# A change to a kernel

A Trainium2 kernel in raw Bass. Each change is traced through the code before it is run; then its result is given, and at the end why.

## The inputs

From the reference program:

~~~python
D_MODEL = 1024
BATCH = 1
SEQ = 256
DEPTH = 2
GRID_W = 64
CTX_LEN = 256
HEAD_DIM = 64
BRANCH_WIDTH = D_MODEL // 2
N_BRANCH = 4
DIFF_HEADS = BRANCH_WIDTH // (2 * HEAD_DIM)
NA_HEADS = BRANCH_WIDTH // HEAD_DIM
NA_KH = 8
NA_KW = 16
GQA_Q_HEADS = BRANCH_WIDTH // HEAD_DIM
GQA_KV_HEADS = 2
SWA_Q_HEADS = BRANCH_WIDTH // HEAD_DIM
SWA_KV_HEADS = 2
SWA_WINDOW = 128
Q_BLOCK = 128
D_FF = ((8 * D_MODEL // 3 + 255) // 256) * 256
FFN_RES_WEIGHT = 0.5
ROPE_THETA = 10000.0
NORM_EPS = 1e-6
N_MOD = 9
kernel_name = "hybrid_gated_branch_dit_block"
_drawn_inputs = setup_inputs
def setup_inputs(seed: int = 0) -> dict:
    key = jax.random.key(seed)
    ks = jax.random.split(key, 20)
    _, in_width = _segments()
    f32 = jnp.float32
    def w(k, shape, fan_in, mult=1.0):
        return jax.random.normal(k, shape, f32) * (mult * fan_in ** -0.5)
    def gain(k, shape):
        return 1.0 + 0.05 * jax.random.normal(k, shape, f32)
    return {
        "x": jax.random.normal(ks[0], (BATCH, SEQ, D_MODEL), f32),
        "c": jax.random.normal(ks[1], (BATCH, D_MODEL), f32),
        "ctx": jax.random.normal(ks[2], (BATCH, CTX_LEN, D_MODEL), f32),
        "c_ctx": jax.random.normal(ks[3], (D_MODEL,), f32),
        "w_mod": w(ks[4], (DEPTH, D_MODEL, N_MOD * D_MODEL), D_MODEL, 0.5),
        "b_mod": 0.02 * jax.random.normal(ks[5], (DEPTH, N_MOD * D_MODEL), f32),
        "norm_gain": gain(ks[6], (DEPTH, 6, D_MODEL)),
        "ffn_w_gate": w(ks[7], (DEPTH, 2, D_MODEL, D_FF), D_MODEL),
        "ffn_w_up": w(ks[8], (DEPTH, 2, D_MODEL, D_FF), D_MODEL),
        "ffn_w_down": w(ks[9], (DEPTH, 2, D_FF, D_MODEL), D_FF),
        "w_in": w(ks[10], (DEPTH, D_MODEL, in_width), D_MODEL),
        "w_branch": w(ks[11], (DEPTH, N_BRANCH, BRANCH_WIDTH, D_MODEL), BRANCH_WIDTH),
        "w_out": w(ks[12], (DEPTH, D_MODEL, D_MODEL), D_MODEL),
        "diff_lambda": 0.1 * jax.random.normal(ks[13], (DEPTH, 4, HEAD_DIM), f32),
        "diff_subln": gain(ks[14], (DEPTH, 2 * HEAD_DIM)),
        "na_bias": 0.1 * jax.random.normal(ks[15], (DEPTH, NA_HEADS, 2 * NA_KH - 1, 2 * NA_KW - 1), f32),
        "qk_norm": gain(ks[16], (DEPTH, 2, HEAD_DIM)),
        "sink": 0.5 * jax.random.normal(ks[17], (DEPTH, SWA_Q_HEADS), f32),
    }
def setup_inputs(seed=0):
    import zlib
    import numpy as np
    out = dict(_drawn_inputs(seed))
    spreads = {}
    factors = {'diff_lambda': 4.549,
     'diff_subln': 2.866,
     'na_bias': 32.311,
     'qk_norm': 8.0,
     'sink': 63.607}
    for name, (base, spread) in spreads.items():
        noise = np.random.default_rng([zlib.crc32(name.encode()), seed]).standard_normal(out[name].shape)
        drawn = base * np.exp(spread * noise) if base else spread * noise
        out[name] = jnp.asarray(drawn.astype(out[name].dtype))
    for name, factor in factors.items():
        out[name] = (out[name] * factor).astype(out[name].dtype)
    return out
~~~

## The kernel

This version passes the check below. Parts that the changes do not touch are left out, as marked.

~~~python
import math
from contextlib import ExitStack
import numpy as np
import concourse.bass as bass
from concourse import mybir
F32 = mybir.dt.float32
F32R = mybir.dt.float32r
ALU = mybir.AluOpType
ACT = mybir.ActivationFunctionType
AX = mybir.AxisListType
P = 128
D = 1024
DEPTH = 2
S_X = 256
S_C = 256
S_ALL = S_X + S_C
GRID_W = 64
HD = 64
KT = D // P
BW = D // 2
BT = BW // P
# ... lines 22 to 59 left out
    at, after = MOD_FIRST * KT, {}
# ... lines 61 to 76 left out
    at, starts = 0, {}
# ... lines 78 to 86 left out
        self.sem, self.base = sem, base
    def at(self, k):
        return self.base + k
# ... lines 90 to 92 left out
    def new(self, name, total):
        if name not in self.sems:
            self.sems[name] = self.ctx.enter_context(self.nc.semaphore(name))
            self.counts[name] = 0
        s = Signal(self.sems[name], self.counts[name])
        self.counts[name] += total
        return s
def past(k):
    return not isinstance(k, int) or k > 0
# ... lines 102 to 104 left out
def build(nc, tokens, small, cond, weights, mods, na_rows, h_kept, c_kept, out, stop=None):
    STARTS, N_UNITS = unit_starts()
    WIDTHS = [DOWN_K[u % 4] if name.startswith("down") else 8 for layer in range(DEPTH) for name, count in layer_units(layer) for u in range(count)]
    with ExitStack() as ctx:
# ... lines 109 to 113 left out
        KB = 1024
        at = 0
# ... lines 116 to 148 left out
        proj = place("proj", [12, S_ALL], F32, big - 16 * KB)
        at_mix = big + 8 * KB
        q_high = place("q_high", [BT, S_ALL], F32R, at_mix)
        q_low = place("q_low", [BT, S_ALL], F32R, at_mix + 8 * KB)
        q_all = place("q_all", [BT, S_ALL], F32, at_mix)
        k_all = place("k_all", [BT, S_ALL], F32, at_mix + 16 * KB)
# ... lines 155 to 160 left out
        prob = place("prob", [2, 2, S_ALL], F32, at_mix + 64 * KB)
        gate = place("gate", [KT, S_ALL], F32, at_mix + 72 * KB)
# ... lines 163 to 170 left out
        ps = ctx.enter_context(nc.psum_tensor("ps", [P, 8, 512], F32))
# ... lines 172 to 182 left out
        signals = Signals(nc, ctx)
# ... lines 184 to 213 left out
        def split_high(act, n):
            s, width = n % SLOTS, WIDTHS[n]
            act.wait_ge(landed[s].sem, (n // SLOTS + 1) * 16)
            act.activation(w_high[:, s, 0:width], raw[s][:, 0:width], ACT.Copy).then_inc(high_made.sem, 1)
        def split_low(dve, n):
            s, width = n % SLOTS, WIDTHS[n]
            dve.wait_ge(high_made.sem, n + 1)
            dve.tensor_tensor(w_low[s][:, 0:width], raw[s][:, 0:width],
                              w_high[:, s, 0:width], ALU.subtract).then_inc(low_made.sem, 1)
        def product_high(pe, n, n0, outs, x_high, x_low, first=True, before=None):
# ... lines 224 to 231 left out
        def product_low(pe, n, n0, outs, x_high, last=True):
# ... lines 233 to 238 left out
        def product(pe, n, n0, outs, x_high, x_low, first=True, last=True, before=None):
# ... lines 240 to 257 left out
        def mod_copy(act, g):
# ... lines 259 to 261 left out
            act.activation(mod_row[:, :], ps[:, mod_bank(g), 0:MOD_COLS], ACT.Copy).then_inc(mod_copied.sem, 1)
# ... lines 263 to 270 left out
        def mod_add(dve, g):
            dve.wait_ge(mod_turned.sem, g + 1)
            tiles = slice(KT * MOD_ORDER[g], KT * (MOD_ORDER[g] + 1))
            dve.tensor_tensor(mod[:, tiles].rearrange("p (j c) s -> p c j s", c=2), ps[:, 5, 0:2 * KT].rearrange("p (c j s) -> p c j s", c=2, s=2),
                              b_mod[:, tiles].rearrange("p (j c) s -> p c j s", c=2), ALU.add).then_inc(mod_added.sem, 1)
        def mod_tile(dve, q):
# ... lines 277 to 283 left out
            for s in range(2):
                done = dve.tensor_tensor_reduce(out=ps[:, 4 + 2 * s:6 + 2 * s].rearrange("p a b -> p (a b)"), in0=mod_raw[i % MOD_SLOTS][:, :], in1=c_all[:, s],
                                                scale=1.0, scalar=b_mod[:, tile, s:s + 1], op0=ALU.mult, op1=ALU.add,
# ... lines 287 to 304 left out
        class Modulation(Stage):
# ... lines 306 to 323 left out
            def scalar(self, act):
# ... lines 325 to 331 left out
                for l in range(DEPTH):
                    act.wait_ge(self.lam_steps.sem, self.lam_steps.at(5 * l + 3))
                    act.activation(lam[:, l, 2:4], lam[:, l, 0:2], ACT.Exp).then_inc(self.lam_exp.sem, 1)
# ... lines 335 to 339 left out
            def vector(self, dve):
                dve.wait_ge(loaded.sem, loaded.at(48))
                st = self.lam_steps
                for l in range(DEPTH):
# ... lines 344 to 346 left out
                    dve.tensor_tensor(prod, dl[:, :, 0], dl[:, :, 1], ALU.mult).then_inc(st.sem, 1)
                    dve.wait_ge(st.sem, st.at(5 * l + 1))
                    dve.tensor_reduce(lam[:, l, 0:2], prod, AX.X, ALU.add).then_inc(st.sem, 1)
                    dve.tensor_scalar(lam[:, l, 6:7], smv("subln", l, DEPTH), 1.0 - lam_init, None, ALU.mult).then_inc(st.sem, 1)
                    dve.wait_ge(self.lam_exp.sem, self.lam_exp.at(l + 1))
                    dve.tensor_tensor(lam[:, l, 4:5], lam[:, l, 3:4], lam[:, l, 2:3], ALU.subtract).then_inc(st.sem, 1)
                    dve.wait_ge(st.sem, st.at(5 * l + 4))
                    dve.tensor_scalar(lam[:, l, 5:6], lam[:, l, 4:5], -lam_init, None, ALU.add).then_inc(st.sem, 1)
# ... lines 355 to 363 left out
        def root(act, of, into, steps, scale):
            act.activation(into, of, ACT.Ln, scale=scale, bias=eps[:, 0:1]).then_inc(steps.sem, 1)
            act.wait_ge(steps.sem, steps.at(1))
            act.activation(into, into, ACT.Exp, scale=-0.5).then_inc(steps.sem, 1)
        class Norm(Stage):
# ... lines 369 to 393 left out
            def sums(self, pe):
# ... lines 395 to 414 left out
            def scalar(self, act):
# ... lines 416 to 425 left out
                for k in range(KT):
# ... lines 427 to 434 left out
                    act.activation(u_high[:, k, 0:T], sq[:, k % 2, 0:T], ACT.Copy).then_inc(self.high.sem, 1)
            def vector(self, dve):
# ... lines 437 to 443 left out
                def scale_y(k):
                    dve.tensor_tensor(y[:, k, 0:T], y[:, k, 0:T], r, ALU.mult).then_inc(self.y_scaled.sem, 1)
                def add_y(k):
                    dve.wait_ge(self.y_scaled.sem, self.y_scaled.at(k + 1))
                    dve.tensor_tensor(h[:, k, 0:T], h[:, k, 0:T], y[:, k, 0:T], ALU.add).then_inc(self.h_ready.sem, 1)
                def low(k):
                    dve.wait_ge(self.high.sem, self.high.at(k + 1))
                    dve.tensor_tensor(u_low[:, k, 0:T], sq[:, k % 2, 0:T], u_high[:, k, 0:T], ALU.subtract).then_inc(self.ready.sem, 1)
                if self.result:
                    dve.wait_ge(self.y_root.sem, self.y_root.at(2))
                    dve.wait_ge(self.summed.sem, self.summed.at(2))
                    dve.tensor_tensor(ssq[:, 0:T], ps[:, 2, 0:T], r, ALU.mult).then_inc(steps.sem, 1)
# ... lines 456 to 458 left out
                    dve.scalar_tensor_tensor(out=ssq[:, 0:T], in0=ps[:, 3, 0:T], scalar=2.0, in1=ssq[:, 0:T],
                                             op0=ALU.mult, op1=ALU.add).then_inc(steps.sem, 1)
                    dve.wait_ge(steps.sem, steps.at(2))
                    dve.tensor_tensor(ssq[:, 0:T], ssq[:, 0:T], r, ALU.mult).then_inc(steps.sem, 1)
                    dve.wait_ge(steps.sem, steps.at(3))
                    dve.tensor_tensor(power[:, 0:T], power[:, 0:T], ssq[:, 0:T], ALU.add).then_inc(steps.sem, 1)
# ... lines 465 to 471 left out
                for k in range(KT):
# ... lines 473 to 476 left out
                    dve.tensor_tensor(tmp[:, k % 2, 0:T], h[:, k, 0:T], R, ALU.mult).then_inc(self.scaled.sem, 1)
# ... lines 478 to 496 left out
        class Hidden(Stage):
# ... lines 498 to 549 left out
            def gated(self, dve, i, f, n):
# ... lines 551 to 555 left out
                dve.tensor_tensor(hid[:, f, 0:T], silu_g[:, f, 0:T], ps[:, 2 * f + 1, 0:T], ALU.mult).then_inc(self.steps.sem, 1)
# ... lines 557 to 561 left out
                dve.tensor_tensor(dst_l, hid[:, f, 0:T], dst_h, ALU.subtract).then_inc(self.ready.sem, 1)
        class Result(Stage):
# ... lines 564 to 603 left out
            def add(self, dve, m, b):
                T = self.T
                if m < KT - 1:
# ... lines 607 to 609 left out
                    else:
                        dve.wait_ge(self.squares.sem, self.squares.at(m))
                        dve.tensor_tensor(ssq[:, 0:T], ssq[:, 0:T], sq[:, b, 0:T], ALU.add).then_inc(self.squares.sem, 1)
# ... lines 613 to 615 left out
                dve.tensor_tensor(hy[:, b, 0:T] if m else cross[:, 0:T], y[:, m, 0:T], h[:, m, 0:T], ALU.mult).then_inc(self.crossed.sem, 1)
# ... lines 617 to 621 left out
                dve.tensor_tensor(energy[:, 0:T], energy[:, 0:T], sq_y[:, b, 0:T], ALU.add).then_inc(self.energies.sem, 1)
# ... lines 623 to 625 left out
                dve.tensor_tensor(cross[:, 0:T], cross[:, 0:T], hy[:, b, 0:T], ALU.add).then_inc(self.crosses.sem, 1)
        class Down(Result):
# ... lines 628 to 632 left out
            def rows(self, body):
# ... lines 634 to 677 left out
        class Residual(Stage):
# ... lines 679 to 690 left out
            def scalar(self, act):
                act.wait_ge(self.summed.sem, self.summed.at(1))
                root(act, ps[:, 7, 0:self.T], rstd[:, 0, 0:self.T], self.y_root, 1.0 / D)
            def vector(self, dve):
# ... lines 695 to 697 left out
                def scale_y(k):
                    dve.tensor_tensor(y[:, k, 0:T], y[:, k, 0:T], rstd[:, 0, 0:T], ALU.mult).then_inc(self.y_scaled.sem, 1)
                scale_y(0)
                for k in range(KT):
# ... lines 702 to 704 left out
                    dve.tensor_tensor(h[:, k, 0:T], h[:, k, 0:T], y[:, k, 0:T], ALU.add).then_inc(self.h_ready.sem, 1)
        class Branch(Stage):
            def __init__(self, layer, index, T, norm, before):
                self.l, self.index, self.b, self.T, self.norm, self.before = layer, index, BRANCHES[index], T, norm, before
# ... lines 709 to 714 stand in the diff
                self.prep += [(i, T, q_all[:, i]) for i in range(BT)]
                n = len(self.prep)
                self.steps = []
                for t in range(BT):
                    self.steps += [(t, q, 0, S_ALL) for q in (0, P)]
                    if T > S_X:
                        self.steps += [(t, q, S_X, S_C) for q in (S_X, S_X + P)]
                J = self.J = len(self.steps)
                NP = self.NP = J // 2
                follows = BRANCHES[index + 1] if index + 1 < len(BRANCHES) else None
                self.window = [("gate", m, T) for m in range(KT)]
                if follows:
                    self.window += [("proj", t, T if t < BT else S_ALL) for t in range(BT + 2 * N_K[follows])]
                self.n_window = STARTS[layer, b + "window"]
                self.n_mix = STARTS[layer, b + "mix"]
# ... lines 730 to 752 left out
                self.taken = signals.new("product_taken", len(self.window))
                self.v_turned = signals.new("v_turned", 4)
                self.v_zeroed = signals.new("v_zeroed", 1 if b == "C" else 0)
# ... lines 756 to 764 left out
                self.part_made = signals.new("qk_made", n)
                self.scored = signals.new("scores_ready", J)
                self.maxed = signals.new("row_max", J)
# ... lines 768 to 773 stand in the diff
                self.pt_made = signals.new("turned_probs_made", J)
                self.mixed = signals.new("values_mixed", NP)
                self.o_high = signals.new("branch_high_made", NP)
# ... lines 777 to 784 left out
                self.o_done = self.sub_squared if b == "A" else self.o_low
# ... lines 786 to 790 left out
            def carriers(self):
                keys, queries = list(range(self.nk)), list(range(self.nk, len(self.prep)))
                out, rotated = [], keys + queries if self.roped else []
                if self.before:
                    for c in range(BT):
                        turn = [i for i in rotated if min(i, BT - 1) == c] if self.b == "D" else []
# ... lines 797 to 799 left out
                    if self.b == "D":
                        rotated = []
                items = keys + queries
                n = self.ahead - (self.b == "C")
                for g in range(self.ahead):
                    turn = rotated[4 * g:4 * g + 4]
                    h = g - (self.b == "C")
                    out.append(("gate", g, turn, items[len(items) * h // n:len(items) * (h + 1) // n] if h >= 0 else []))
                return out
            def values(self, v, tt):
                if not self.padded:
# ... lines 811 to 816 stand in the diff
                return u if u < HEAD else 6 + u % 2
            def projection_width(self, u):
                return self.T if self.slots[u] < BT else S_ALL
            def first_projections(self, pe):
                n1 = STARTS[self.l, "Aproj"]
                self.norm.head(pe, [self.projection_bank(u) for u in range(HEAD)], self.projection_width(0))
                for u in range(self.tiles):
                    W, bank = self.projection_width(u), self.projection_bank(u)
                    if u < HEAD:
                        self.norm.head_low(pe, u, bank, W)
# ... lines 827 to 829 left out
                    product(pe, n1 + u, n1 + u, [(ps[:, bank, 0:W], [(k, k) for k in range(KT)])],
                            lambda k: u_high[:, k, 0:W], lambda k: u_low[:, k, 0:W])
# ... lines 832 to 843 stand in the diff
                    pe.wait_ge(self.projected.sem, self.projected.at(self.tiles))
                product_high(pe, n, n, outs, lambda k: u_high[:, k, 0:W], lambda k: u_low[:, k, 0:W])
# ... lines 846 to 848 left out
            def mix_unit(self, pe, c):
                if c == 0:
# ... lines 851 to 857 stand in the diff
                b, T, J, NP = self.b, self.T, self.J, self.NP
                if not self.before:
                    self.first_projections(pe)
                pe.wait_ge(self.staged.sem, self.staged.at(self.staged_at))
                for tt in range(4):
                    for c in range(self.nk):
                        v = pe.transpose(ps[:, tt, c * P:(c + 1) * P], proj[:, BT + self.nk + c, tt * P:(tt + 1) * P], ident)
# ... lines 865 to 867 left out
                for kind, c, _, _ in self.carriers():
                    if kind == "gate":
# ... lines 870 to 873 left out
                    for i in self.head_items(c):
# ... lines 875 to 879 left out
                        W = self.prep[i][1]
                        pe.matmul(ps[:, i % 4, 0:W], pairs, sq[:, i % 2, 0:W], start=True, stop=True).then_inc(self.head_summed.sem, 1)
                pe.wait_ge(self.part_made.sem, self.part_made.at(len(self.prep)))
                pe.wait_ge(self.v_made.sem, self.v_made.at(4))
                if b == "C":
                    pe.wait_ge(self.v_zeroed.sem, self.v_zeroed.at(1))
                if self.before:
                    pe.wait_ge(self.before.merged.sem, self.before.merged.at(KT))
# ... lines 888 to 898 stand in the diff
                    pe.wait_ge(self.probs.sem, self.probs.at(j + 1))
                    if past(j):
                        pe.wait_ge(self.pt_made.sem, self.pt_made.at(j))
                    for s in range(1 if b == "A" else 2):
                        for c in range(nkeys // P):
                            m = pe.transpose(ps[:, 2 + s, c * P:(c + 1) * P], prob[:, j % 2, s, c * P:(c + 1) * P], ident)
                    m.then_inc(self.flipped.sem, 1)
                def mix(p):
                    t, _, key, nkeys = self.steps[2 * p]
                    vt = t if self.nk == BT else 0
                    pe.wait_ge(self.pt_made.sem, self.pt_made.at(2 * p + 2))
                    if p >= 2:
                        pe.wait_ge(self.o_done.sem, self.o_done.at(p - 1))
                    heads = [(s, c) for s in range(1 if b == "A" else 2) for c in range(nkeys // P)]
# ... lines 913 to 919 stand in the diff
                def sub_sum(p):
                    pe.wait_ge(self.sub_squared.sem, self.sub_squared.at(p + 1))
# ... lines 922 to 932 stand in the diff
                    if j % 2 == 0 and j:
                        mix(j // 2 - 1)
# ... lines 935 to 937 left out
                for at, (w, part) in enumerate(self.points[2 * J + 1]):
# ... lines 939 to 951 left out
            def window_taken(self, act, w):
                kind, t, W = self.window[w]
# ... lines 954 to 962 stand in the diff
                load_ln_exp(act)
                for i in range(n):
                    act.wait_ge(self.head_summed.sem, self.head_summed.at(i + 1))
                    W = self.prep[i][1]
                    act.activation(self.rstd_of(i)[:, 0:W], ps[:, i % 4, 0:W], ACT.Ln, scale=1.0 / HD, bias=eps[:, 0:1]).then_inc(self.head_rstd.sem, 1)
                for i in range(n):
                    act.wait_ge(self.head_rstd.sem, self.head_rstd.at(i + 1))
                    r = self.rstd_of(i)[:, 0:self.prep[i][1]]
                    act.activation(r, r, ACT.Exp, scale=-0.5).then_inc(self.head_rstd.sem, 1)
            def rstd_of(self, i):
                return head_rstd[:, i] if i < 4 else rstd[:, 0]
            def head_square(self, act, i):
                slot, W, _ = self.prep[i]
                if past(i - 1):
                    act.wait_ge(self.head_summed.sem, self.head_summed.at(i - 1))
                act.activation(sq[:, i % 2, 0:W], proj[:, slot, 0:W], ACT.Square).then_inc(self.head_squared.sem, 1)
            def keep_qk(self, act, i):
                slot, W, into = self.prep[i]
                if self.roped:
                    act.wait_ge(self.turned.sem, self.turned.at(i + 1))
                act.activation(into[:, 0:W], proj[:, slot, 0:W], ACT.Copy).then_inc(self.part_made.sem, 1)
            def scalar(self, act):
                b, T, J, NP = self.b, self.T, self.J, self.NP
                if not self.before:
                    n1 = STARTS[self.l, "Aproj"]
                    act.wait_ge(h_saved.sem, h_saved.at(16 * KT * (self.l + 1)))
                    for u in range(self.tiles):
                        if u + AHEAD >= HEAD:
                            split_next(act, split_high, n1 + u, n1 + u)
                        W, bank = self.projection_width(u), self.projection_bank(u)
                        act.wait_ge(used.sem, n1 + u + 1)
                        act.activation(proj[:, self.slots[u], 0:W], ps[:, bank, 0:W], ACT.Copy).then_inc(self.projected.sem, 1)
                act.wait_ge(self.staged.sem, self.staged.at(self.staged_at))
                for tt in range(4):
                    act.wait_ge(self.v_turned.sem, self.v_turned.at(tt + 1))
                    into, of = self.values(v_all, tt)
                    act.activation(into, of, ACT.Copy).then_inc(self.v_made.sem, 1)
# ... lines 1000 to 1016 left out
                def exps(j):
                    nkeys = self.steps[j][3]
                    act.wait_ge(self.shifted.sem, self.shifted.at(j + 1))
                    if past(j - 1):
                        act.wait_ge(self.flipped.sem, self.flipped.at(j - 1))
                    if b == "D":
# ... lines 1023 to 1029 stand in the diff
                    nkeys, ns = self.steps[j][3], 1 if b == "A" else 2
                    half = slice(j % 2 * P, (j % 2 + 1) * P)
                    act.wait_ge(self.flipped.sem, self.flipped.at(j + 1))
                    if j >= 4:
                        act.wait_ge(self.mixed.sem, self.mixed.at(j // 2 - 1))
                    act.activation(pt[:, j // 2 % 2, 0:ns, 0:nkeys // P, half], ps[:, 2:2 + ns, 0:nkeys].rearrange("p s (c q) -> p s c q", q=P),
                                   ACT.Copy).then_inc(self.pt_made.sem, 1)
                def high_of_out(p):
                    t, q, _, _ = self.steps[2 * p]
                    bank = 4 + p % 2
                    act.wait_ge(self.mixed.sem, self.mixed.at(p + 1))
                    if b == "A":
                        act.activation(o_a[:, t, q:q + S_X], ps[:, bank, 0:S_X], ACT.Copy).then_inc(self.o_high.sem, 1)
                        if p >= 2:
                            act.wait_ge(self.sub_summed.sem, self.sub_summed.at(p - 1))
# ... lines 1045 to 1051 stand in the diff
                            o = act.activation(q_high[rows, t, q:q + S_X], ps[rows, bank, s * S_X:(s + 1) * S_X], ACT.Copy)
                    o.then_inc(self.o_high.sem, 1)
                def sub_root(p):
# ... lines 1055 to 1059 left out
                    r = rstd[:, p % 2, 0:S_X]
                    act.activation(r, ps[:, 4 + p % 2, S_X:2 * S_X], ACT.Ln, scale=1.0 / P, bias=eps[:, 0:1]).then_inc(self.sub_rstd.sem, 1)
                    act.wait_ge(self.sub_rstd.sem, self.sub_rstd.at(2 * p + 1))
                    act.activation(r, r, ACT.Exp, scale=-0.5).then_inc(self.sub_rstd.sem, 1)
                def sub_high(p):
                    t, q, _, _ = self.steps[2 * p]
                    act.wait_ge(self.sub_scaled.sem, self.sub_scaled.at(p + 1))
                    act.activation(q_high[:, t, q:q + S_X], tmp[:, p % 2, 0:S_X], ACT.Copy).then_inc(self.sub_high.sem, 1)
# ... lines 1068 to 1098 left out
            def ropes(self, dve, items):
                def buffer(i):
                    return sq[:, i % 4 // 2, i % 2 * S_X:(i % 2 + 1) * S_X]
                for i in items:
                    if past(i - 3):
                        dve.wait_ge(self.turned.sem, self.turned.at(i - 3))
                    dve.stream_shuffle(buffer(i), proj[:, self.prep[i][0], 0:S_X], [(p + 16) % 32 for p in range(32)])\
                        .then_inc(self.shuffled.sem, 1)
                for i in items:
                    dve.wait_ge(self.shuffled.sem, self.shuffled.at(i + 1))
                    dve.tensor_tensor(buffer(i), buffer(i), sm("sin"), ALU.mult).then_inc(self.sined.sem, 1)
                for i in items:
                    x = proj[:, self.prep[i][0], 0:S_X]
                    dve.wait_ge(self.cosined.sem, self.cosined.at(i + 1))
                    dve.wait_ge(self.sined.sem, self.sined.at(i + 1))
                    dve.tensor_tensor(x, x, buffer(i), ALU.add).then_inc(self.turned.sem, 1)
            def head_scale(self, dve, i):
                slot, W, _ = self.prep[i]
                dve.wait_ge(self.head_rstd.sem, self.head_rstd.at(len(self.prep) + i + 1))
                g = smv("qk_gain", self.l, DEPTH)[:, (1 if slot >= BT else 0):(2 if slot >= BT else 1)]
# ... lines 1119 to 1125 stand in the diff
                    z = ps[:, b0 + r, 0:T]
                    if self.index == 0:
                        dve.scalar_tensor_tensor(out=acc[:, m, 0:T], in0=gate[:, m, 0:T], scalar=1.0, in1=z,
                                                 op0=ALU.add, op1=ALU.mult).then_inc(self.merged.sem, 1)
                    else:
                        if past(m - 1):
                            dve.wait_ge(self.merged.sem, self.merged.at(m - 1))
                        dve.scalar_tensor_tensor(out=tmp[:, m % 2, 0:T], in0=gate[:, m, 0:T], scalar=1.0, in1=z,
                                                 op0=ALU.add, op1=ALU.mult).then_inc(self.gated.sem, 1)
                        dve.wait_ge(self.gated.sem, self.gated.at(m + 1))
                        dve.tensor_tensor(acc[:, m, 0:T], acc[:, m, 0:T], tmp[:, m % 2, 0:T], ALU.add).then_inc(self.merged.sem, 1)
            def vector(self, dve):
                b, T, J, NP = self.b, self.T, self.J, self.NP
# ... lines 1139 to 1144 left out
                for kind, c, turn, _ in self.carriers():
                    if kind == "mix":
                        n = self.before.n_mix + c
# ... lines 1148 to 1155 left out
                        if self.normed and c == 0:
                            dve.wait_ge(self.head_normed.sem, self.head_normed.at(len(self.prep)))
                    self.ropes(dve, turn)
# ... lines 1159 to 1165 stand in the diff
                        dve.wait_ge(bias_landed[f % NA_SLOTS].sem, 16 * (n // NA_SLOTS + 1))
                        dve.scalar_tensor_tensor(out=both[:, :, 0:S_X], in0=na_bias[:, f % NA_SLOTS], scalar=1.0 / SCALE,
                                                 in1=both[:, :, 0:S_X], op0=ALU.mult, op1=ALU.add).then_inc(self.masked.sem, 1)
                        dve.wait_ge(self.masked.sem, self.masked.at(f + 1))
                    if b == "D" and key == 0:
                        a = P - q
                        m = smv("mask", pattern="p (i s k) -> p i s k", i=2, s=2)[:, q // P]
                        dve.tensor_tensor(both[:, :, a:a + P], both[:, :, a:a + P], m, ALU.add).then_inc(self.masked.sem, 1)
                        dve.wait_ge(self.masked.sem, self.masked.at(f + 1))
                    if past(j - 1):
                        dve.wait_ge(self.probs.sem, self.probs.at(j - 1))
                    dve.tensor_reduce(stat[:, j % 2, 0], both[:, :, 0:nkeys], AX.X, ALU.max).then_inc(self.maxed.sem, 1)
                    dve.wait_ge(self.maxed.sem, self.maxed.at(j + 1))
# ... lines 1179 to 1186 stand in the diff
                        dve.tensor_scalar(stat[:, j % 2, 1], stat[:, j % 2, 0], -SCALE, None, ALU.mult).then_inc(self.shifted.sem, 1)
                def scale_probs(j):
                    nkeys = self.steps[j][3]
                    st = stat[:, j % 2]
# ... lines 1191 to 1197 stand in the diff
                        dve.reciprocal(st[:, 3], total).then_inc(self.sums.sem, 1)
                        dve.wait_ge(self.sums.sem, self.sums.at(3 * j + 1))
                        dve.tensor_scalar(prob[:, j % 2, 0, 0:nkeys], prob[:, j % 2, 0, 0:nkeys], st[:, 3, 0:1], None, ALU.mult)
                        dve.tensor_scalar(st[:, 4, 1:2], st[:, 3, 1:2], lam[:, self.l, 5:6], None, ALU.mult).then_inc(self.sums.sem, 2)
                        dve.wait_ge(self.sums.sem, self.sums.at(3 * j + 3))
                        dve.scalar_tensor_tensor(out=prob[:, j % 2, 0, 0:nkeys], in0=prob[:, j % 2, 1, 0:nkeys], scalar=st[:, 4, 1:2],
                                                 in1=prob[:, j % 2, 0, 0:nkeys], op0=ALU.mult, op1=ALU.add).then_inc(self.probs.sem, 1)
                    else:
                        dve.reciprocal(st[:, 3], total).then_inc(self.sums.sem, 1 if b == "D" else 3)
                        dve.wait_ge(self.sums.sem, self.sums.at(3 * j + 3))
                        for s in range(2):
                            m = dve.tensor_scalar(prob[:, j % 2, s, 0:nkeys], prob[:, j % 2, s, 0:nkeys], st[:, 3, s:s + 1], None, ALU.mult)
                        m.then_inc(self.probs.sem, 1)
                def low_of_out(p):
                    t, q, _, _ = self.steps[2 * p]
# ... lines 1213 to 1219 stand in the diff
                        rows = slice(s * HD, (s + 1) * HD)
                        o = dve.tensor_tensor(q_low[rows, t, q:q + S_X], ps[rows, bank, s * S_X:(s + 1) * S_X],
                                              q_high[rows, t, q:q + S_X], ALU.subtract)
                    o.then_inc(self.o_low.sem, 1)
                def sub_scale(p):
                    t, q, _, _ = self.steps[2 * p]
                    dve.wait_ge(self.sub_rstd.sem, self.sub_rstd.at(2 * p + 2))
                    dve.scalar_tensor_tensor(out=tmp[:, p % 2, 0:S_X], in0=o_a[:, t, q:q + S_X], scalar=lam[:, self.l, 6:7],
                                             in1=rstd[:, p % 2, 0:S_X], op0=ALU.mult, op1=ALU.mult).then_inc(self.sub_scaled.sem, 1)
                def sub_low(p):
                    t, q, _, _ = self.steps[2 * p]
# ... lines 1231 to 1242 stand in the diff
                    if b == "A":
                        for p in self.subs(j - 1):
                            sub_scale(p)
# ... lines 1246 to 1250 left out
                if b != "A":
                    low_of_out(NP - 1)
                    self.window_splits(dve, split_low, 2 * J + 1)
                    return
                for p in self.subs(J - 2):
                    sub_low(p)
                for p in self.subs(J - 1):
# ... lines 1258 to 1263 left out
            def pool(self, pool):
# ... lines 1265 to 1267 left out
                if self.roped:
                    for i, (slot, W, _) in enumerate(self.prep):
                        x = proj[:, slot, 0:S_X]
                        pool.wait_ge(self.shuffled.sem, self.shuffled.at(i + 1))
                        pool.tensor_tensor(x, x, sm("cos"), ALU.mult).then_inc(self.cosined.sem, 1)
# ... lines 1273 to 1285 left out
        class Merge(Stage):
# ... lines 1287 to 1290 left out
            def tensor(self, pe):
                pe.wait_ge(self.branch.y_ready.sem, self.branch.y_ready.at(self.branch.y_count))
                for c in range(BT):
                    self.branch.mix_unit(pe, c)
            def scalar(self, act):
                for c in range(BT):
                    n = self.branch.n_mix + c
                    split_next(act, split_high, n, n)
                    if c == 0:
                        act.wait_ge(self.branch.o_low.sem, self.branch.o_low.at(self.branch.NP))
                    for m in (2 * c, 2 * c + 1):
                        act.wait_ge(self.branch.merged.sem, self.branch.merged.at(m + 1))
                        act.activation(a_high[:, m, 0:self.T], acc[:, m, 0:self.T], ACT.Copy, scale=0.5).then_inc(self.high.sem, 1)
            def vector(self, dve):
                for c in range(BT):
# ... lines 1306 to 1308 left out
                    for m in (2 * c, 2 * c + 1):
                        dve.wait_ge(self.high.sem, self.high.at(m + 1))
                        dve.scalar_tensor_tensor(out=a_low[:, m, 0:self.T], in0=acc[:, m, 0:self.T], scalar=0.5, in1=a_high[:, m, 0:self.T],
                                                 op0=ALU.mult, op1=ALU.subtract).then_inc(self.low.sem, 1)
        class Out(Result):
# ... lines 1314 to 1331 left out
            def vector(self, dve):
                self.gains(dve)
                for m in range(KT):
                    n = self.n0 + m
                    split_next(dve, split_low, n, n)
                    self.add(dve, m, m % 2)
        result, norms, mixers = None, {}, {}
        stages.append(Modulation())
        for layer in range(DEPTH):
            last = layer == DEPTH - 1
            for j in range(3):
                T = S_ALL if j < 2 or not last else S_X
                norm = norms[layer, j] = Norm(layer, j, T, result)
                stages.append(norm)
                if j == 1:
                    T = S_X if last else S_ALL
                    branches = []
# ... lines 1349 to 1354 stand in the diff
                    result = Out(layer, T, merge)
                else:
# ... lines 1357 to 1360 left out
        residual = Residual(DEPTH - 1, 2, S_X, result)
# ... lines 1362 to 1366 left out
        def _(sp):
# ... lines 1368 to 1415 left out
            for k in range(KT):
                sp.wait_ge(residual.h_ready.sem, residual.h_ready.at(k + 1))
                sp.dma_start(out[:, k], h[:, k, 0:S_X]).then_inc(stored.sem, 16)
# ... lines 1419 to 1443 left out
    seg, at = {}, 0
# ... lines 1445 to 1452 left out
def lay_out(inp):
# ... lines 1454 to 1468 left out
    for l in range(DEPTH):
        def ffn(j):
            both = np.stack([k8(a["ffn_w_gate"][l, j]), k8(a["ffn_w_up"][l, j])], 1)
# ... lines 1472 to 1522 left out
    rows = S_X // GRID_W
# ... lines 1524 to 1549 left out
~~~

## The check

Each version is built for the chip and then run in the instruction-level simulator with its race detector on. The run must end, and the outputs must be finite and agree with the reference within bounds. A version can fail by a data race, a semaphore race, a deadlock, NaN or inf, wrong values, a read of memory that it has not written, or a refusal by the build. The simulator fills memory that was never written with NaN and refuses most reads of bytes that still belong to an earlier tile.

## Change 1, to the kernel above

~~~diff
--- before.py
+++ after.py
@@ -709,6 +709,8 @@
                 b = self.b
                 self.nk = N_K[b]
                 self.tiles = BT + 2 * self.nk
+                self.deep = b == "D" or b == "C" and T == S_X
+                self.early = 2 if self.deep else 1
                 self.padded = self.nk == 1
                 self.roped, self.normed = b != "B", b == "C"
                 self.prep = [(BT + i, S_ALL, k_all[:, i]) for i in range(self.nk)]
@@ -768,6 +770,7 @@
                 self.shifted = signals.new("shift_ready", J)
                 self.sunk = signals.new("sink_shifted", J if b == "D" else 0)
                 self.expd = signals.new("exp_ready", J)
+                self.capped = signals.new("row_max_with_sink", J if b == "D" else 0)
                 self.sums = signals.new("sum_steps", 3 * J)
                 self.probs = signals.new("probs_ready", J)
                 self.flipped = signals.new("probs_turned", J)
@@ -811,6 +814,14 @@
                     return v[:, tt, 0:self.nk * P], ps[:, tt, 0:self.nk * P]
                 return (v[:, tt, 0:6 * HD].rearrange("p (s x) -> p s x", s=2)[:, :, 0:HD],
                         ps[:, tt, 0:P].rearrange("p (s x) -> p s x", s=2))
+            def score_bank(self, j):
+                return 6 * (j % 2) if self.deep else 0
+            def window_bank(self, w):
+                return 5 if self.deep else 6 + w % 2
+            def out_of(self, p):
+                return ps[:, 4, p % 2 * S_X:(p % 2 + 1) * S_X] if self.deep else ps[:, 4 + p % 2, 0:S_X]
+            def mix_bank(self, c):
+                return 4 + 2 * (c % 2) if self.mix_swapped else 6 - 2 * (c % 2)
             def head_items(self, c):
                 return [i for i in range(len(self.prep)) if self.normed and i // 2 == c]
             def projection_bank(self, u):
@@ -832,12 +843,13 @@
             def window_part(self, pe, w, part):
                 kind, t, W = self.window[w]
                 n = self.n_window + w
-                outs = [(ps[:, 6 + w % 2, 0:W], [(k, k) for k in range(KT)])]
+                outs = [(ps[:, self.window_bank(w), 0:W], [(k, k) for k in range(KT)])]
                 if part == "low":
                     product_low(pe, n, n, outs, lambda k: u_high[:, k, 0:W])
                     return
-                if w >= 2:
-                    pe.wait_ge(self.taken.sem, self.taken.at(w - 1))
+                banks = 1 if self.deep else 2
+                if w >= banks:
+                    pe.wait_ge(self.taken.sem, self.taken.at(w - banks + 1))
                 elif self.before:
                     pe.wait_ge(self.before.merged.sem, self.before.merged.at(6))
                 else:
@@ -851,7 +863,7 @@
                     pe.wait_ge(self.taken.sem, self.taken.at(len(self.window)))
                 if c >= 2:
                     pe.wait_ge(self.merged.sem, self.merged.at(2 * c - 2))
-                T, n, b0 = self.T, self.n_mix + c, 6 - 2 * (c % 2)
+                T, n, b0 = self.T, self.n_mix + c, self.mix_bank(c)
                 product(pe, n, n, [(ps[:, b0 + r, 0:T], [(4 * r + k, k) for k in range(BT)]) for r in range(2)],
                         lambda k: q_high[:, k, 0:T], lambda k: q_low[:, k, 0:T])
             def tensor(self, pe):
@@ -888,11 +900,11 @@
                 def scores(j):
                     t, q, key, nkeys = self.steps[j]
                     kt = t if self.nk == BT else 0
-                    if past(j):
-                        pe.wait_ge(self.expd.sem, self.expd.at(j))
+                    if past(j + 1 - self.early):
+                        pe.wait_ge(self.expd.sem, self.expd.at(j + 1 - self.early))
                     for s in range(2):
                         rows = slice(s * HD, (s + 1) * HD)
-                        m = pe.matmul(ps[:, s, 0:nkeys], q_all[rows, t, q:q + P], k_all[rows, kt, key:key + nkeys], start=True, stop=True)
+                        m = pe.matmul(ps[:, self.score_bank(j) + s, 0:nkeys], q_all[rows, t, q:q + P], k_all[rows, kt, key:key + nkeys], start=True, stop=True)
                     m.then_inc(self.scored.sem, 1)
                 def flip(j):
                     nkeys = self.steps[j][3]
@@ -913,7 +925,7 @@
                     apart = b == "B"
                     n = len(heads) // 2 if apart else len(heads)
                     for a, (s, c) in enumerate(heads):
-                        into = ps[:, 4 + p % 2, s * S_X:(s + 1) * S_X] if apart else ps[:, 4 + p % 2, 0:S_X]
+                        into = ps[:, 4 + p % 2, s * S_X:(s + 1) * S_X] if apart else self.out_of(p)
                         col = s if self.padded else vt
                         m = pe.matmul(into, v_all[:, key // P + c, col * P:(col + 1) * P], pt[:, p % 2, s, c], start=a % n == 0, stop=a % n == n - 1)
                     m.then_inc(self.mixed.sem, 1)
@@ -922,11 +934,12 @@
                     if p >= 2:
                         pe.wait_ge(self.sub_rstd.sem, self.sub_rstd.at(2 * p - 3))
                     pe.matmul(ps[:, 4 + p % 2, S_X:2 * S_X], ones[:, :], sq[:, p % 2, 0:S_X], start=True, stop=True).then_inc(self.sub_summed.sem, 1)
-                scores(0)
+                for j in range(self.early):
+                    scores(j)
                 self.window_parts(pe, 0)
                 for j in range(J):
-                    if j + 1 < J:
-                        scores(j + 1)
+                    if j + self.early < J:
+                        scores(j + self.early)
                     self.window_parts(pe, 1 + 2 * j)
                     if b == "A" and j % 2 and j >= 3:
                         sub_sum((j - 3) // 2)
@@ -954,9 +967,9 @@
                 n = self.n_window + w
                 act.wait_ge(used.sem, n + 1)
                 if kind == "gate":
-                    i = act.activation(gate[:, t, 0:W], ps[:, 6 + w % 2, 0:W], ACT.Tanh, scale=0.5)
+                    i = act.activation(gate[:, t, 0:W], ps[:, self.window_bank(w), 0:W], ACT.Tanh, scale=0.5)
                 else:
-                    i = act.activation(proj[:, t, 0:W], ps[:, 6 + w % 2, 0:W], ACT.Copy)
+                    i = act.activation(proj[:, t, 0:W], ps[:, self.window_bank(w), 0:W], ACT.Copy)
                 i.then_inc(self.taken.sem, 1)
             def heads_rstd(self, act):
                 n = len(self.prep)
@@ -1023,7 +1036,7 @@
                         act.wait_ge(self.sunk.sem, self.sunk.at(j + 1))
                         act.activation(stat[:, j % 2, 4], stat[:, j % 2, 3], ACT.Exp)
                     for s in range(2):
-                        e = act.activation(prob[:, j % 2, s, 0:nkeys], ps[:, s, 0:nkeys], ACT.Exp,
+                        e = act.activation(prob[:, j % 2, s, 0:nkeys], ps[:, self.score_bank(j) + s, 0:nkeys], ACT.Exp,
                                            bias=stat[:, j % 2, 1, s:s + 1], scale=SCALE, accum_out=stat[:, j % 2, 2, s:s + 1])
                     e.then_inc(self.expd.sem, 1)
                 def keep_probs(j):
@@ -1045,7 +1058,7 @@
                         act.activation(sq[:, p % 2, 0:S_X], ps[:, bank, 0:S_X], ACT.Square).then_inc(self.sub_squared.sem, 1)
                         return
                     if b != "B":
-                        o = act.activation(q_high[:, t, q:q + S_X], ps[:, bank, 0:S_X], ACT.Copy)
+                        o = act.activation(q_high[:, t, q:q + S_X], self.out_of(p), ACT.Copy)
                     else:
                         for s in range(2):
                             rows = slice(s * HD, (s + 1) * HD)
@@ -1119,7 +1132,7 @@
                 dve.scalar_tensor_tensor(out=proj[:, slot, 0:W], in0=proj[:, slot, 0:W], scalar=g, in1=self.rstd_of(i)[:, 0:W],
                                          op0=ALU.mult, op1=ALU.mult).then_inc(self.head_normed.sem, 1)
             def merge(self, dve, c):
-                b0, T = 6 - 2 * (c % 2), self.T
+                b0, T = self.mix_bank(c), self.T
                 dve.wait_ge(used.sem, self.n_mix + c + 1)
                 for r in range(2):
                     m = 2 * c + r
@@ -1159,7 +1172,7 @@
                 def row_max(j):
                     t, q, key, nkeys = self.steps[j]
                     f = sum(step[2] == 0 for step in self.steps[:j])
-                    both = ps[:, 0:2]
+                    both = ps[:, self.score_bank(j):self.score_bank(j) + 2]
                     dve.wait_ge(self.scored.sem, self.scored.at(j + 1))
                     if b == "B" and key == 0:
                         n = self.l * 8 + f
@@ -1179,8 +1192,8 @@
                     if b == "D":
                         sink = smv("sink", self.l, DEPTH, "p (t s) -> p t s", s=2)[:, t]
                         dve.scalar_tensor_tensor(out=stat[:, j % 2, 5], in0=stat[:, j % 2, 0], scalar=SCALE, in1=sink,
-                                                 op0=ALU.mult, op1=ALU.max).then_inc(self.sums.sem, 1)
-                        dve.wait_ge(self.sums.sem, self.sums.at(3 * j + 1))
+                                                 op0=ALU.mult, op1=ALU.max).then_inc(self.capped.sem, 1)
+                        dve.wait_ge(self.capped.sem, self.capped.at(j + 1))
                         dve.tensor_tensor(stat[:, j % 2, 3], sink, stat[:, j % 2, 5], ALU.subtract).then_inc(self.sunk.sem, 1)
                         dve.tensor_scalar(stat[:, j % 2, 1], stat[:, j % 2, 5], -1.0, None, ALU.mult).then_inc(self.shifted.sem, 1)
                     else:
@@ -1191,7 +1204,7 @@
                     total = st[:, 2]
                     dve.wait_ge(self.expd.sem, self.expd.at(j + 1))
                     if b == "D":
-                        dve.tensor_tensor(st[:, 5], st[:, 2], st[:, 4], ALU.add).then_inc(self.sums.sem, 1)
+                        dve.tensor_tensor(st[:, 5], st[:, 2], st[:, 4], ALU.add).then_inc(self.sums.sem, 2)
                         dve.wait_ge(self.sums.sem, self.sums.at(3 * j + 2))
                         total = st[:, 5]
                     if b == "A":
@@ -1213,7 +1226,7 @@
                     bank = 4 + p % 2
                     dve.wait_ge(self.o_high.sem, self.o_high.at(p + 1))
                     if b != "B":
-                        dve.tensor_tensor(q_low[:, t, q:q + S_X], ps[:, bank, 0:S_X], q_high[:, t, q:q + S_X], ALU.subtract)\
+                        dve.tensor_tensor(q_low[:, t, q:q + S_X], self.out_of(p), q_high[:, t, q:q + S_X], ALU.subtract)\
                             .then_inc(self.o_low.sem, 1)
                         return
                     for s in range(2):
@@ -1231,12 +1244,13 @@
                     dve.wait_ge(self.sub_high.sem, self.sub_high.at(p + 1))
                     dve.tensor_tensor(q_low[:, t, q:q + S_X], tmp[:, p % 2, 0:S_X], q_high[:, t, q:q + S_X], ALU.subtract)\
                         .then_inc(self.sub_low.sem, 1)
-                row_max(0)
+                for j in range(self.early):
+                    row_max(j)
                 self.window_splits(dve, split_low, 0)
                 scale_probs(0)
                 for j in range(J):
-                    if j + 1 < J:
-                        row_max(j + 1)
+                    if j + self.early < J:
+                        row_max(j + self.early)
                     self.window_splits(dve, split_low, 1 + 2 * j)
                     if j + 1 < J:
                         scale_probs(j + 1)
@@ -1349,6 +1363,8 @@
                     for i in range(len(BRANCHES)):
                         branches.append(Branch(layer, i, T, norm, branches[-1] if branches else None))
                         mixers[layer, BRANCHES[i]] = branches[-1]
+                    for i, branch in enumerate(branches):
+                        branch.mix_swapped = i + 1 < len(branches) and branches[i + 1].deep
                     stages += branches
                     merge = Merge(layer, T, branches[-1])
                     stages.append(merge)
~~~

### Trace

1. The hunks, in order.
- `__init__`: `deep` (branch D, or C when `T == S_X`), `early` = 2 or 1.
- New signal `capped`, J counts for D.
- Helpers: `score_bank` (0/1 or 6/7), `window_bank` (5), `out_of` (halves of bank 4), `mix_bank` (reads `mix_swapped`).
- `window_part`: bank from `window_bank`; `taken` wait with `banks`.
- `mix_unit`, `merge`: `b0 = mix_bank(c)`.
- `scores`: `expd` wait at `j + 1 - early`; bank from `score_bank`.
- `mix`: output into `out_of(p)`.
- PE loop: scores run `early` steps ahead.
- `window_taken`, `exps`, `high_of_out`, `row_max`: the new banks.
- `row_max` for D: increments `capped` in place of `sums`.
- `scale_probs` for D: the add increments `sums` by 2.
- `low_of_out`: reads `out_of(p)`.
- Vector loop: `row_max` runs `early` steps ahead.
- Build loop: sets `mix_swapped` when the following branch is deep.

2. Which branches are deep, and J. In layer 0, `T = S_ALL`: only D is deep, with four steps per `t`, so J = 16 and NP = 8. In layer 1, `T = S_X`: C and D are deep, J = 8, NP = 4. `mix_swapped` is set right after the branches are constructed, before `stages += branches`, so it exists when `mix_bank` runs. For a non-deep branch `early` = 1, `score_bank` = 0, `window_bank` = `6 + w % 2`, and the loops reduce to the old ones.

3. Semaphore totals for D. `sums` per step: the add gives 2, the reciprocal gives `1 if b == "D" else 3` = 1, total 3, matching `3 * J`. The waits `at(3 * j + 2)` and `at(3 * j + 3)` fall on those two instructions. `capped` gets one increment per `row_max`, J in all, each awaited at `j + 1` directly after it. The counts agree.

4. Score banks on PE. Order: scores(0) into 0/1, scores(1) into 6/7, then for j = 0 scores(2) into 0/1 with wait `expd.at(1)`, which is exps(0), the last reader of 0/1. scores(3) into 6/7 waits `expd.at(2)` = exps(1). scores(15) waits `expd.at(14)` = exps(13), same parity. `row_max(j)` precedes exps(j) through `shifted`, so its accesses are covered too. Entry: scores(1) has `past(0)` false and no wait of its own, but `pe.wait_ge(self.before.merged.sem, self.before.merged.at(KT))` stands earlier and covers all merge reads of banks 4 to 7.

5. Vector order in a deep branch: row_max(0), row_max(1), scale_probs(0); j = 0: row_max(2), scale_probs(1); j = 1: row_max(3), scale_probs(2); and so on. Can this cycle? row_max(2) waits `probs.at(1)` = scale_probs(0), issued earlier on the same queue, and `scored.at(3)`, whose scores(2) needs only exps(0). row_max(3) waits `probs.at(2)` = scale_probs(1), also earlier; scores(3) needs exps(1), which needs `shifted.at(2)` only, since `past(0)` is false. A middle trip: exps(5) needs `flipped.at(4)` = flip(3), which needs `probs.at(4)` = scale_probs(3), issued at j = 2, before row_max(5) at j = 3. The printed waits all point backwards. The scalar loop (lines 1068 to 1098) and `self.points` are left out.

6. `stat[:, j % 2]` has two slots. Is a slot overwritten early? row_max(j + 2) writes fields 0, 1, 3, 5 of slot j % 2 after `probs.at(j + 1)`, which follows scale_probs(j) and so exps(j). For D, field 5 of slot 1 is written by row_max(1), read there, then rewritten by scale_probs(1) after `expd.at(2)`, which follows `sunk` and `shifted` of step 1. Field 3 is read by exps(1) before that same `expd` count. The `probs.at(j - 1)` wait closes the reuse.

7. Bank 5 for windows. With `banks` = 1, window w ≥ 1 waits `taken.at(w)`, the activation of window w − 1, before `product_high`. Window 0 takes `before.merged.at(6)`, already exceeded by `merged.at(KT)`. One accumulation group is open at a time provided low(w − 1) precedes high(w), which `used` and `taken` require; the placement in `points` is not printed.

8. `mix_bank` swapped: c = 0 → 4/5, c = 1 → 6/7, c = 2 → 4/5, c = 3 → 6/7. c = 2 waits `merged.at(2)` (merge of c = 0), c = 3 waits `merged.at(4)` (merge of c = 1): correct pairs. `merge` uses the same function. The waits at c = 0 include `taken.at(len(self.window))`; the line before it is left out. The last mix unit now lies in 6/7, and a window issued among the carriers into bank 5 would wait `merged.at(6)`, which covers c = 2, the last user of 4/5.

9. Bank 4. `out_of(p)` gives columns 0:256 for even p and 256:512 for odd p, both in bank 4 on all 128 partitions. Values first: `start=True` of mix(1) clears the written-bits of the bank, not the data, as the Trainium skill states in "PSUM — Partial Sum Buffer". Each group finishes before the next starts, since matmuls run in program order, so both halves hold correct sums.

10. Does anything keep mix(p) apart from readers of the other half? The waits of mix(p) are `pt_made.at(2 * p + 2)` and, `if p >= 2`, `o_done.at(p - 1)`. For C and D `o_done` is `o_low`.
- mix(0) increments `mixed` to 1. `high_of_out(0)` (ScalarE) reads columns 0:256, then `low_of_out(0)` (VectorE) waits `o_high.at(1)` and reads them again.
- mix(1) writes columns 256:512. It has no `o_done` wait; it waits `pt_made.at(4)` = keep_probs(3).
- mix(2) waits `o_low.at(1)` = low_of_out(0), but not low_of_out(1), which reads columns 256:512.
- mix(7) waits `o_low.at(6)` = low_of_out(5); low_of_out(6) is uncovered by that line.
That wait was sized for `4 + p % 2`, two banks. The same page states that a TensorE write and a VectorE or ScalarE read on one bank and quadrant collide even at disjoint columns.

11. Does an indirect chain order low_of_out(0) before mix(1)? keep_probs(3) follows flip(3), which follows `probs.at(4)` = scale_probs(3). scale_probs(3) is issued in vector trip j = 2. mix(0) is issued in PE trip j = 2 (`mix(j // 2 - 1)`). In trip j = 2, scale_probs(3) comes ahead of the unprinted tail of the loop (lines 1246 to 1250), where `low_of_out` is called. If low_of_out(0) sits at the tail of trip 2 or later, scale_probs(3) precedes it and nothing awaited by mix(1) follows it. If it sits at the tail of trip 1, it is issued earlier, yet a chain through `probs` would rest on VectorE queue order, with no wait on `o_low`. flip(4) needs scale_probs(4), but its place relative to mix(1) does not involve `o_low` either. The printed lines contain no wait that names `o_low.at(p)` before mix(p); `keep_probs` waits `mixed`, not `o_low`.

12. Operands: `scalar_tensor_tensor`, `tensor_reduce` and the activations keep their shapes; `both` spans 0:2 or 6:8, inside eight banks. Each matmul output fits one bank. The two row tiles of `scores` still write different banks, s = 0 and s = 1. No SBUF is added, and one semaphore is.

13. Weighing. Counts, score banks, `stat` slots, bank 5 and the mix swap close on printed waits. Bank 4 does not: the `o_done` wait of mix(p) covers the readers of p − 2 only, while the readers of p − 1 use the same bank and quadrants. It is met first in branch D of layer 0, at mix(1) against low_of_out(0). The bytes are disjoint, so the sums stay right and the fault is a bank conflict. The uncertainty is the unprinted position of `low_of_out` and `high_of_out`, which could order them indirectly. The forecast is a data race on PSUM bank 4.

Verdict before the run: it fails with a data race (chance of passing: 42 in 100).

### Result

The version failed with a data race.

~~~text
PsumBankConflict: PSUM bank conflict (core 0): PE WRITE(ps) and the earlier DVE READ(ps) both use PSUM bank 4, partitions 0-31, and nothing orders them: the earlier instruction is DVE instruction #1020 and engine PE is only synchronized with DVE instructions through #1019.
Prior Instruction I-6721 : DVE TensorTensor wait:S[branch_high_made]>=25 out=[dt.float32r@q_low_102_set:[[2048, 128], [1, 256]]] in=[dt.float32@ps_set+2048:[[4096, 128], [1, 256]], dt.float32r@q_high_101_set:[[2048, 128], [1, 256]]] op=AluOpType.subtract  update:S[branch_low_made]++1
Current Instruction I-14560 :  PE Matmult wait:S[turned_probs_made]>=52 out=[dt.float32@ps_set+2304:[[4096, 128], [1, 256]]] in=[dt.float32@pt_110_set+2048:[[4096, 128], [1, 256]], dt.float32@v_all_105_set+1024:[[2048, 128], [1, 128]]] start_tensor_calc=True stop_tensor_calc=False tile_size=(128, 128) tile_position=(0, 0) 
~~~

## Trying a fix

Steps 9 to 11 and 13 found it. `branch_high_made` >= 25 is 24 counts from A, B and C plus 1: `low_of_out(0)`, DVE #1020. `turned_probs_made` >= 52 is 48 plus 4: `mix(1)` at `ps_set+2304`. PE knows DVE only through #1019. The repair must make `mix(p)` await `low_of_out(p - 1)`.

~~~diff
--- before.py
+++ after.py
@@ -920,6 +920,7 @@
                     vt = t if self.nk == BT else 0
                     pe.wait_ge(self.pt_made.sem, self.pt_made.at(2 * p + 2))
-                    if p >= 2:
-                        pe.wait_ge(self.o_done.sem, self.o_done.at(p - 1))
+                    behind = 1 if self.deep else 2
+                    if p >= behind:
+                        pe.wait_ge(self.o_done.sem, self.o_done.at(p - behind + 1))
                     heads = [(s, c) for s in range(1 if b == "A" else 2) for c in range(nkeys // P)]
                     apart = b == "B"
~~~

In deep branches `mix(p)` now waits `o_low.at(p)`, which follows both reads of the other half of bank 4, so the next ScalarE read is apart from them too. No count changes. The new wait could close a cycle, but #1019 and #1020 suggest that `low_of_out(0)` directly follows `scale_probs(3)`, early enough. The larger doubt is a fault hidden behind this one, such as single-bank windows against the left-out `points` order. Chance of passing: 76 in 100.

The patched version passed the check.

The run confirms that the patch cures the fault: `mix(p)` now awaits the readers of `p - 1` in deep branches, and the left-out lines close no cycle with it. It was not run on a chip. Given up is the overlap of `mix(p)` with those readers, which one bank on the same quadrants does not allow. The rest of change 1 stays, with no hunk tested alone.

## Why change 1 failed

The deciding rule is in the Trainium skill, "PSUM — Partial Sum Buffer": a TensorE write and a VectorE read on one bank and quadrant collide even at disjoint columns, raise an error and mostly corrupt the read. A chip would be harmed whenever the two overlap (not run). Before the change, `4 + p % 2` gave neighbouring `p` different banks, so a wait for the readers of p − 2 sufficed.

The trace in hindsight. Step 10 decided it. Step 13 understates the harm in "The bytes are disjoint, so the sums stay right": the page cited in step 10 states that colliding readers mostly get wrong data, disjoint columns included, so `q_low` could be wrong on a chip. Step 11 rested on the left-out position of `low_of_out`; the message settles that doubt, since the last DVE instruction known to PE is the one just before the read. Steps 5, 7 and 8 also rested on left-out lines; the patched version leaves those places unchanged and passes. Three side remarks do not hold, without changing the verdict. Step 5 says exps(1) needs `shifted.at(2)` only, but in branch D it also waits `sunk.at(2)`. Step 8 calls the line before the `taken` wait left out, but it is the printed `if c == 0:`. Step 7's "already exceeded by `merged.at(KT)`" is unsupported: the `carriers` loop with its gate items stands before that wait, so a window 0 issued there rests on `merged.at(6)` and the swap, as step 8 says.

To carry over. When a change folds two alternating PSUM banks into two column halves of one bank on the same partitions, recheck the producer's wait: a matmul for p must be ordered after the ScalarE and VectorE readers of p − 1, not only of p − 2, because exclusion goes by bank and quadrant, not by columns.
